# A change to a kernel

A Trainium2 kernel in raw Bass. Each change is traced through the code before it is run; then its result is given, and at the end why.

## The inputs

From the reference program:

~~~python
D_MODEL = 1024
BATCH = 1
SEQ = 2048
DEPTH = 1
DEC_BATCH = 8
DEC_SEQ = 4
PAST_LEN = 2048
PAGE_SIZE = 128
CHUNK = 128
A_GROUPS = 4
A_WIDTH = D_MODEL // 2
A_GROUP_DIM = A_WIDTH // A_GROUPS
HEAD_DIM = 64
B_HEADS = (D_MODEL // 2) // HEAD_DIM
B_KV_HEADS = 2
B_GROUP = B_HEADS // B_KV_HEADS
WINDOW = 128
ROPE_THETA = 10000.0
N_BRANCH = 2
N_GROUPS = 4
EXPERTS_PER_GROUP = 8
N_EXPERTS = N_GROUPS * EXPERTS_PER_GROUP
TOP_K = 2
EXPERT_HIDDEN = D_MODEL // 4
MOE_BLOCK = 128
EPS = 1e-6
Q_WIDTH = B_HEADS * HEAD_DIM
KV_WIDTH = B_KV_HEADS * HEAD_DIM
PROJ_SPLITS = [A_WIDTH, 2 * A_WIDTH, 2 * A_WIDTH + Q_WIDTH, 2 * A_WIDTH + Q_WIDTH + KV_WIDTH, 2 * A_WIDTH + Q_WIDTH + 2 * KV_WIDTH]
PROJ_COLS = 2 * A_WIDTH + Q_WIDTH + 2 * KV_WIDTH + N_BRANCH * D_MODEL
kernel_name = "gated_parallel_chunkmlp_swa_hmoe_step"
_drawn_inputs = setup_inputs
def setup_inputs(seed: int = 0) -> dict:
    key = jax.random.key(seed)
    ks = jax.random.split(key, 32)
    f32 = jnp.float32
    def nrm(k, shape, scale=1.0):
        return jax.random.normal(k, shape, f32) * scale
    L = DEPTH
    D = D_MODEL
    cw = min(WINDOW, PAST_LEN)
    return {
        'x_prompt': nrm(ks[0], (BATCH, SEQ, D)),
        'x_sample': nrm(ks[1], (DEC_BATCH, DEC_SEQ, D)),
        'cache_k': nrm(ks[2], (L, DEC_BATCH, cw, B_KV_HEADS, HEAD_DIM)),
        'cache_v': nrm(ks[3], (L, DEC_BATCH, cw, B_KV_HEADS, HEAD_DIM)),
        'c_prompt': nrm(ks[4], (BATCH, D)),
        'c_sample': nrm(ks[5], (DEC_BATCH, D)),
        'w_ada': nrm(ks[6], (L, D, 6 * D), 0.5 * D ** -0.5),
        'b_ada': nrm(ks[7], (L, 6 * D), 0.02),
        'norm1_g': 1.0 + nrm(ks[8], (L, D), 0.02),
        'w_in': nrm(ks[9], (L, D, PROJ_COLS), D ** -0.5),
        'ln_v_g': 1.0 + nrm(ks[10], (L, A_WIDTH), 0.02),
        'ln_v_b': nrm(ks[11], (L, A_WIDTH), 0.02),
        'w_s': nrm(ks[12], (L, A_GROUPS, CHUNK, CHUNK), CHUNK ** -0.5),
        'b_s': 1.0 + nrm(ks[13], (L, A_GROUPS, CHUNK), 0.02),
        'attn_sinks': nrm(ks[14], (L, B_HEADS), 0.5),
        'w_pa': nrm(ks[15], (L, A_WIDTH, D), A_WIDTH ** -0.5),
        'w_pb': nrm(ks[16], (L, Q_WIDTH, D), Q_WIDTH ** -0.5),
        'w_o': nrm(ks[17], (L, D, D), D ** -0.5),
        'norm2_g': 1.0 + nrm(ks[18], (L, D), 0.02),
        'w_rg': nrm(ks[19], (L, D, N_GROUPS), D ** -0.5),
        'b_rg': nrm(ks[20], (L, N_GROUPS), 0.01),
        'w_re': nrm(ks[21], (L, D, N_EXPERTS), D ** -0.5),
        'b_re': nrm(ks[22], (L, N_EXPERTS), 0.01),
        'w_gate': nrm(ks[23], (L, N_EXPERTS, D, EXPERT_HIDDEN), D ** -0.5),
        'w_up': nrm(ks[24], (L, N_EXPERTS, D, EXPERT_HIDDEN), D ** -0.5),
        'w_down': nrm(ks[25], (L, N_EXPERTS, EXPERT_HIDDEN, D), EXPERT_HIDDEN ** -0.5),
        'normf_g': 1.0 + nrm(ks[26], (D,), 0.02),
    }
def setup_inputs(seed=0):
    import zlib
    import numpy as np
    out = dict(_drawn_inputs(seed))
    spreads = {}
    factors = {'cache_k': 2.884,
     'norm1_g': 2.69,
     'ln_v_g': 2.686,
     'ln_v_b': 2.755,
     'b_s': 8.0,
     'attn_sinks': 63.882,
     'norm2_g': 5.338,
     'b_rg': 8.0,
     'b_re': 8.0,
     'normf_g': 7.669}
    for name, (base, spread) in spreads.items():
        noise = np.random.default_rng([zlib.crc32(name.encode()), seed]).standard_normal(out[name].shape)
        drawn = base * np.exp(spread * noise) if base else spread * noise
        out[name] = __import__('jax').numpy.asarray(drawn.astype(out[name].dtype))
    for name, factor in factors.items():
        out[name] = (out[name] * factor).astype(out[name].dtype)
    return out
~~~

## The kernel

This version passes the check below. Parts that the changes do not touch are left out, as marked.

~~~python
from contextlib import ExitStack
import numpy as np
import concourse.bass as bass
from concourse import mybir
F32 = mybir.dt.float32
F32R = mybir.dt.float32r
I32 = mybir.dt.int32
U32 = mybir.dt.uint32
ALU = mybir.AluOpType
ACT = mybir.ActivationFunctionType
AX_X = mybir.AxisListType.X
P = 128
# ... lines 13 to 18 left out
NT = SEQ // P
# ... lines 20 to 23 left out
NH = 8
# ... lines 25 to 28 left out
NE = N_GROUPS * PER_GROUP
# ... lines 30 to 32 left out
MIX_COLS = 2 * AW + NH * HD + 2 * NKV * HD
# ... lines 34 to 36 left out
REGION = (TOKENS + P - 1) // P * P
MAX_BLOCKS = (2 * TOKENS + NE * P) // P
TABLE = (NE + 1) * REGION + P
ROUTE_STEPS = 18
RING = 4
# ... lines 42 to 47 stand in the diff
    def __init__(self, tile, per):
        self.base, self.n, self.per = tile * per, 0, per
    def next(self):
# ... lines 51 to 55 left out
def constants():
# ... lines 57 to 72 left out
    small = np.zeros((P, 48), np.float32)
# ... lines 74 to 80 left out
def program(nc, a, outs):
    stack = ExitStack()
    with stack:
        def dram(name, shape, dt=F32):
            return nc.dram_tensor(name, shape, dt).ap()
# ... lines 86 to 96 left out
        kept = {
            "counts": stack.enter_context(nc.sbuf_tensor("expert_counts", [P, NE], F32)),
            "ident": stack.enter_context(nc.sbuf_tensor("identity", [P, P], F32)),
            "c_t": stack.enter_context(nc.sbuf_tensor("silu_c_T", [P, KD, 1 + DEC_B], F32)),
        }
        sb, sem = tools(nc, stack)
        kept["tools"] = sb, sem
        kept["small"] = sb("small", [P, 48])
# ... lines 105 to 113 left out
def tools(nc, ctx):
    def sb(name, shape, dt=F32):
        return ctx.enter_context(nc.sbuf_tensor(name, shape, dt))
# ... lines 117 to 128 left out
def banks(nc, ctx, name):
    return [ctx.enter_context(nc.psum_tensor(f"{name}{n}", [P, 512], F32)) for n in range(8)]
def three(pe, out, left, right, first=True, last=True):
    nc_mm = pe.matmul
    nc_mm(out, left[0], right[0], start=first, stop=False)
    nc_mm(out, left[1], right[0], start=False, stop=False)
    return nc_mm(out, left[0], right[1], start=False, stop=last)
def sweep_mixers(nc, a, s, kept, outs):
    k_prompt, v_prompt, k_sample, v_sample, chunk_v = outs[2:]
    with ExitStack() as ctx:
        sb, sem = tools(nc, ctx)
        ps = kept["banks"]
        raws, _, sample_T, first_h = kept["gates"]
        gate_raw = lambda k: raws[k // KD][:, k % KD, :]
        with nc.sbuf_tensor("w_mix_raw", [P, KD, MIX_COLS], F32) as w_raw:
            pass
        w_lo = sb("w_mix_lo", [P, KD, MIX_COLS], F32R)
        with nc.sbuf_tensor("w_ada_slices", [P, KD - 1, 2 * D], F32) as w_ada:
# ... lines 147 to 207 left out
        smp_turned, smp_scored, smp_dve, smp_max, smp_kept = [sem(f"sample_{n}") for n in ("turned", "pe", "dve", "max", "kept")]
        passed = sem("waits_passed")
# ... lines 210 to 221 left out
        chosen = t1[:, :].rearrange("p (j m) -> p j m", j=4)
# ... lines 223 to 239 left out
        def _(sp):
# ... lines 241 to 300 left out
            def ahead(i):
# ... lines 302 to 398 left out
        def _(act):
# ... lines 400 to 433 left out
            def turned(i, m, first):
                act.wait_ge(qk_turned, i + 1)
                nc.scalar.copy(qT[:, :, 0:m], ps[0][:, :].rearrange("p (k m) -> p k m", m=P)[:, :, 0:m]).then_inc(qT_ready, 1)
                if not first:
                    act.wait_ge(k_moved, i)
                nc.scalar.copy(kT[:, 1, 0:m], ps[1][:, 0:m]).then_inc(kT_ready, 1)
# ... lines 440 to 516 left out
        def _(dve):
# ... lines 518 to 589 left out
            def softmax(i, half, first):
# ... lines 591 to 596 left out
                wide = lambda n: mask[:, n, :].unsqueeze(1).to_broadcast([P, 2, P])
# ... lines 598 to 633 left out
                nc.vector.tensor_tensor(pT[:, NH:, :], kept["ident"][:, :].unsqueeze(1).to_broadcast([P, NH, P]),
                                        sc[:, :, P:P + 1].to_broadcast([P, NH, P]), ALU.mult).then_inc(diag_ready, 1)
# ... lines 636 to 753 left out
        def _(pe):
            ident = kept["ident"]
# ... lines 756 to 926 left out
def gate_a(nc, a, s, kept, sem, ps, weights, shared):
    with ExitStack() as ctx:
        sb = lambda name, shape, dt=F32: ctx.enter_context(nc.sbuf_tensor(name, shape, dt))
        w, raw, raw_in, raw_hi, raw_lo, raw_used, sample_T, quarter = weights
        Q = D // 4
# ... lines 932 to 951 left out
        passed = sem("ga_waits_passed")
        shared.update(passed=passed, gated=gated, pa_done=pa_done, pb_done=pb_done, tanhed=tanhed, ma_ready=ma_ready, pb_ready=pb_ready,
                      stored_ma=stored_ma, stored_pb=stored_pb, ada_rows=ada_rows, ada_stored=ada_stored)
# ... lines 955 to 1042 left out
        def on_vector(dve):
# ... lines 1044 to 1162 left out
def gate_b(nc, a, s, kept, sem, ps, weights, shared, small, ready, early, ahead, load_ahead):
    with ExitStack() as ctx:
        sb = lambda name, shape, dt=F32: ctx.enter_context(nc.sbuf_tensor(name, shape, dt))
        KW = 2 * KD
        w, raw, raw_in, raw_hi, raw_lo, raw_used, sample_T, quarter = weights
        Q = D // 4
# ... lines 1169 to 1171 left out
        with nc.sbuf_tensor("ahead_down", [P, DOWN], F32) as ahead_down:
            pass
        hb = sb("h_parts_b", [P, 2 * D], F32R)
        with nc.sbuf_tensor("ahead_T", [P, AHEAD, D], F32) as ahead_T:
# ... lines 1176 to 1189 left out
        before = sb("before", [P, P])
        ones = sb("ones", [P, P])
        half = kept["half"]
        FILL = 3 * TABLE // (2 * P)
        assert 3 * TABLE % (2 * P) == 0 and FILL % 3 == 0 and FILL <= D
        empty = h2T[:, 0:FILL].bitcast(I32)
        tb = sb("rms_b", [P, 8])
        r = sb("route", [P, 256])
        idx8 = sb("route_idx", [P, 8], U32)
# ... lines 1199 to 1205 stand in the diff
        quarters = sb("quarters", [P, P])
        mT_s = sample_T[:, 0:KD, :].rearrange("p k m -> p (k m)")
        wide = lambda m: D if m == P else Q
        pieces = lambda m: [slice(n * 512, (n + 1) * 512) for n in range(2)] if m == P else [slice(0, Q)]
        turned_rows = lambda m, k: slice(k * P, (k + 1) * P) if m == P else slice(k % 2 * P + k // 2 * MS, k % 2 * P + k // 2 * MS + MS)
        is_last = lambda i: isinstance(i, int) and i == NT
        x_rows = lambda i: tg if is_last(i) else x
        is_late = lambda i: isinstance(i, int) and i >= NT - 1
# ... lines 1214 to 1220 left out
        x1_step, x1_ready, x1_sumsq, root = sem("gb_x1_step"), sem("gb_x1"), ready["sumsq"], ready["root"]
        mean, gate1_halved, gate_weighted = ready["mean"], sem("gb_ready_consts"), sem("gb_gated_b")
        h2_step, h2_ready, h2_turned, h2T_ready = sem("gb_h2_step"), sem("gb_h2"), sem("gb_h2_turned"), sem("gb_h2T")
        logits, r_step, g_diff, g_exp, v_diff, v_exp = [sem(f"gb_{n}") for n in ("logits", "r_step", "g_diff", "g_exp", "v_diff", "v_exp")]
        chosen, ranked, slot_ready = sem("gb_chosen"), sem("gb_ranked"), sem("gb_slots")
# ... lines 1226 to 1229 left out
        passed = shared["passed"]
        took, fullest, cells, records, rows = kept["ahead"]
        top, top_i, fields = sb("fullest_counts", [P, 8]), sb("fullest_index", [P, 8], U32), sb("ahead_fields", [P, 12])
        ah_step, ah_vector, ah_scalar, ah_tensor = sem("ah_vector_steps"), sem("ah_vector_done"), sem("ah_scalar_done"), sem("ah_tensor_done")
        records_in, rows_in, a_weights, a_stored = sem("ah_records_in"), sem("ah_rows_in"), sem("ah_w_in"), sem("ah_stored")
        SELECTED, ROWS, H = 1, 2, (3, 4)
        ROWS_T, TANH, HIDDEN_T, RESULT = (1, 2), (3, 5), (4, 7), (6, 8)
        TURNED, GATE_UP, H_TURNED, OUT = (1, 2), (3, 5), (4, 7), (6, 8)
        a_rows, a_rows_T = (ma, pb), [ahead_T[:, n, :] for n in range(AHEAD)]
# ... lines 1239 to 1241 left out
        late_out, late_rows_T = 0, 6
        a_weight = lambda n: records[:, n, 2:3].bitcast(F32)
# ... lines 1244 to 1250 stand in the diff
                nc.scalar.copy(w(0, k), raw(k)).then_inc(raw_hi, 1)
        landed = lambda k: used(k) + 16
        shared["split_gate"] = lambda act: split_weights(act, range(KD))
        def on_sync(sp):
# ... lines 1255 to 1270 left out
            def load_m(i, first=False):
                if not first:
                    sp.wait_ge(merged, i)
                sp.dma_start(ma[:, :], s["ma"][bass.ds((i - 1) * P, P), :]).then_inc(m_in, 16)
                sp.dma_start(pb[:, :], s["pb"][bass.ds((i - 1) * P, P), :]).then_inc(m_in, 16)
            def load_x(i):
                wait_apart(sp, h2_ready, i, passed)
                sp.wait_ge(stored_x1, i * 16)
                sp.dma_start(x[:, :], a["x_prompt"][0, bass.ds((i - 1) * P, P), :]).then_inc(x_in, 16)
            def stores(i, m=P):
                at = lambda rows: rows[bass.ds((i - 1) * P, P), :] if m == P else rows[NT * P:NT * P + MS, :].rearrange("r (j c) -> j r c", j=4)
                sp.wait_ge(x1_ready, i + 1)
                sp.dma_start(at(s["x1"]), x_rows(i)[:, 0:wide(m)]).then_inc(stored_x1, 16)
# ... lines 1284 to 1326 left out
        def on_gpsimd(pool):
# ... lines 1328 to 1343 left out
            table = s["table"].rearrange("(p n c) f -> p n (c f)", p=P, n=2)
# ... lines 1345 to 1357 left out
            def scatter(i, m):
                wait_apart(pool, slot_ready, i + 1, passed)
                at, row = (slots_l, rec_l) if is_last(i) else (slots, rec)
# ... lines 1361 to 1416 left out
                last = nc.tensor.transpose(ps[late_rows_T + k // 4][:, (k % 4) * P:(k % 4 + 1) * P], a_rows[n][:, k * P:(k + 1) * P], kept["ident"][:, :])
# ... lines 1418 to 1431 left out
                last = nc.tensor.transpose(ps[5][:, k * P:(k + 1) * P], a_hidden[:, k * P:(k + 1) * P], kept["ident"][:, :])
# ... lines 1433 to 1440 left out
        ahead.update(store=store_ahead, tanh=tanh_ahead, hidden=hidden_ahead, weigh=weigh_ahead, silu=silu_ahead, turn_hidden=turn_hidden, out=out_ahead)
        def on_scalar(act):
# ... lines 1443 to 1453 left out
            def split(i, m, first=False):
                act.wait_ge(m_turned, i + 1)
                if not first:
                    act.wait_ge(o_done, i)
                for n in range(2):
                    at = slice(n * 512, (n + 1) * 512)
                    last = nc.scalar.copy(mT[0][:, at], ps[2 + n][:, :]) if m == P else None
                (last or nc.scalar.copy(mT_s, ps[2][:, 0:Q])).then_inc(mT_hi, 1)
# ... lines 1462 to 1490 left out
            def frame(i, m=P, m1=P, m2=P, before=P):
                if m1:
                    split(i + 1, m1)
                square(i, m)
                if before:
                    route_groups(i - 1, before)
                    route_pair(i - 1, before)
                if m2:
                    gate(i + 2, m2)
                h2_out(i, m)
                halves_copied(i, m)
# ... lines 1502 to 1505 left out
            def rows_listed():
                act.wait_ge(ah_vector, SELECTED)
                row = act.value_load(cells[0:1, 1:2], min_val=0, max_val=(NE - 1) * REGION)
# ... lines 1509 to 1533 left out
        def on_vector(dve):
# ... lines 1535 to 1546 left out
                nc.vector.tensor_reduce(quarters[:, 0:MS], kept["ident"][:, :].rearrange("p (j r) -> p r j", j=4), AX_X, ALU.add).then_inc(quartered, 1)
# ... lines 1548 to 1550 left out
                nc.vector.tensor_tensor(joins[:, :], kept["ident"][:, 0:NR], kept["ident"][:, P // 2:P // 2 + NR], ALU.add).then_inc(quartered, 1)
# ... lines 1552 to 1563 left out
            def split(i):
                dve.wait_ge(mT_hi, i + 1)
                for n in range(2):
                    at = slice(n * 512, (n + 1) * 512)
                    last = nc.vector.tensor_tensor(mT[1][:, at], ps[2 + n][:, :], mT[0][:, at].bitcast(F32), ALU.subtract)
                last.then_inc(mT_lo, 1)
# ... lines 1570 to 1589 left out
            def route(i, m, between=None):
                c = Count(i, ROUTE_STEPS)
                def step(instruction):
                    instruction.then_inc(r_step, 1)
                    if c.n == 8:
                        wait_apart(dve, r_step, c.next(), passed)
                    else:
                        dve.wait_ge(r_step, c.next())
# ... lines 1598 to 1620 left out
                oh1, oh2, both = r[0:m, 128:160], r[0:m, 160:192], r[0:m, 192:224]
# ... lines 1622 to 1630 left out
            def rank(i, m):
                oh1, oh2 = r[0:m, 128:160], r[0:m, 160:192]
                c = Count(i, 9)
                def step(instruction):
                    instruction.then_inc(k_step, 1)
                    dve.wait_ge(k_step, c.next())
                at, row = (slots_l, rec_l) if is_last(i) else (slots, rec)
# ... lines 1638 to 1660 left out
            def select():
                c = Count(0, 8)
                def step(instruction):
                    instruction.then_inc(ah_step, 1)
                    dve.wait_ge(ah_step, c.next())
                dve.wait_ge(counted, SEEN + 1)
                step(nc.vector.max(top[:, :], kept["counts"][:, :]))
                step(nc.vector.max_index(top_i[:, :], top[:, :], kept["counts"][:, :]))
                step(nc.vector.tensor_copy(fullest[:, 0:1], top_i[:, 0:1]))
                step(nc.vector.tensor_scalar(fullest[:, 1:2], top[:, 0:1], float(AHEAD * P), None, ALU.min))
                step(nc.vector.tensor_scalar(took[:, :], small[:, 0:NE], fullest[:, 0:1], fullest[:, 1:2], ALU.is_equal, ALU.mult))
                step(nc.vector.tensor_copy(cells[:, 0:1], fullest[0:1, 0:1]))
                step(nc.vector.tensor_copy(cells[:, 2:3], took[0:1, 0:1]))
                step(nc.vector.tensor_scalar(fields[:, 0:1], fullest[:, 0:1], float(REGION), None, ALU.mult))
                nc.vector.tensor_copy(cells[:, 1:2], fields[0:1, 0:1]).then_inc(ah_vector, 1)
                c.all()
            def mask_rows():
                c = Count(2, 4)
                def step(instruction):
                    instruction.then_inc(ah_step, 1)
                    dve.wait_ge(ah_step, c.next())
                found, mine = fields[:, 4:8].rearrange("p (n f) -> p n f", n=AHEAD), fields[:, 2:4]
                step(nc.vector.tensor_scalar(fields[:, 2:3], small[:, 40:41], fullest[:, 1:2], None, ALU.is_lt))
                step(nc.vector.tensor_scalar(fields[:, 3:4], small[:, 40:41], float(P), fullest[:, 1:2], ALU.add, ALU.is_lt))
                dve.wait_ge(records_in, 16 * AHEAD)
# ... lines 1686 to 1688 left out
                nc.vector.tensor_scalar(rows[:, :, :], found, float(2 * TOKENS), None, ALU.add).then_inc(ah_vector, 1)
                c.all()
            def frame(i, m=P, m1=P, m2=P, before=P, between=None, within=None):
                split(i + 1)
                norm(i, m, mods if m == P else mods_s)
                if before:
                    route(i - 1, before)
                gate(i + 2, m2)
                if before:
                    rank(i - 1, before)
                if between is not None:
                    between()
                residual(i + 1, m1, mods, within)
            frame(0, m=MS, before=0)
# ... lines 1703 to 1709 stand in the diff
            residual(NT, P, mods)
            route(NT - 1, P, lambda: norm(NT, P, mods))
# ... lines 1712 to 1714 left out
        def on_tensor(pe):
            ident = kept["ident"]
# ... lines 1717 to 1824 left out
            def frame(i, m=P, m1=P, m2=P, before=P):
                if m2:
                    gate(i + 2, m2)
                if m == MS:
                    add_rows()
                    out(i + 1, True)
                turn_h2(i, m)
                if before:
                    rank(i - 1, before)
                if m1 and m2 and m == P:
                    out(i + 1)
                route(i, m)
                if m2:
                    turn_m(i + 2, m2)
                join(i, m)
# ... lines 1840 to 1874 left out
DOWN = 2 * D
# ... lines 1876 to 1880 left out
def load_down(sp, a, ring, e, slot, done):
    ww = ring[:, slot * DOWN:(slot + 1) * DOWN].rearrange("p (k c) -> p k c", k=2)
    sp.dma_start(ww, a["w_down"][0, bass.ds(e, 1), :, :].rearrange("o (k p) d -> p (o k) d", p=P)).then_inc(done, 16)
def list_tables(sb):
    ni = sb("blocks_i", [P, NE], I32)
    f = sb("fields_f", [P, 12])
    lists = sb("block_lists", [1, 3 * P + 3 * NE], I32)
    cells = sb("total_and_rest", [1, 2], I32)
    return ni, f, lists, cells
# ... lines 1890 to 1896 stand in the diff
def gate_places(nc):
    with ExitStack() as ctx:
        split, raws = [], []
        for m in ("gate", "out"):
            with nc.sbuf_tensor(f"w_{m}_raw", [P, KD, D], F32) as w_raw:
                raws.append(w_raw)
            lo, hi = [ctx.enter_context(nc.sbuf_tensor(f"w_{m}_{n}", [P, KD, D], F32R)) for n in ("lo", "hi")]
            split.append((hi, lo))
        sample_T = ctx.enter_context(nc.sbuf_tensor("sample_T", [P, 2 * KD, MS], F32))
        h_parts = ctx.enter_context(nc.sbuf_tensor("h_parts", [P, 2, 2 * D], F32R))
        return raws, split, sample_T, h_parts
def gate_slices(a):
    for k in range(KD):
        yield a["w_in"][0, k * P:(k + 1) * P, GATE_A:GATE_A + D]
    for k in range(4):
# ... lines 1912 to 1947 stand in the diff
        step(nc.vector.tensor_scalar(ni[:, :], ni[:, :], 7, None, ALU.arith_shift_right))
        step(nc.vector.tensor_copy(blocks, ni[:, :]))
# ... lines 1950 to 1998 stand in the diff
    gates = [slot(0)[:, k, :] for k in range(3)]
    rows = [spare[:, k, :] for k in range(NT)] + [slot(1)[:, 0, :]]
# ... lines 2001 to 2006 stand in the diff
        pass
    xT = [[sb(f"gathered_T{n}_{part}", [P, KD, P], F32R) for part in ("hi", "lo")] for n in range(2)]
    wg = ready["split_weights"]
# ... lines 2010 to 2015 left out
    idx = sb("row_tokens", [P, 4, 3], I32)
    rec = sb("row_records", [P, 7, 2], I32)
    quad_rows = sb("quad_records", [P, 3], I32)
    w_in, d_in = ready["w_in"], ready["d_in"]
    w_ready, d_ready = sem("e_w_ready"), sem("e_down_ready")
    idx_in, x_in = [sem(f"e_idx_in{n}") for n in range(4)], (sem("e_x_in0"), sem("e_x_in1"))
# ... lines 2022 to 2025 left out
    down, y_out, stored = sem("e_down"), sem("e_y_out"), (sem("e_stored0"), sem("e_stored1"))
    rec_in = [sem(f"e_rec_in{n}") for n in range(7)]
    gates_in = sem("e_gates_in")
    q_rows_in, q_x_in, q_tensor, q_scalar, q_vector = [sem(f"q_{n}") for n in ("rows_in", "x_in", "tensor_done", "scalar_done", "vector_done")]
# ... lines 2030 to 2035 left out
    sumsq, mean, root, done = ready["sumsq"], ready["mean"], ready["root"], sem("c_done")
# ... lines 2037 to 2046 left out
    passed = ahead["passed"]
# ... lines 2048 to 2050 left out
    TOTAL, REST = 3, 4
    half = lambda slot: {5: 1, 6: 0, 4: 1}.get(slot, slot % 2)
    weight = lambda slot: rec[:, slot, 1:2].bitcast(F32)
    def listed(eng, field, b):
        if field == TOTAL:
# ... lines 2056 to 2061 stand in the diff
    def by_place(eng, field, place, low, high):
        at = 3 * P + field * NE + place
        ap = lists[0:1, at:at + 1] if isinstance(at, int) else lists[0:1, bass.ds(at, 1)]
        return eng.value_load(ap, min_val=low, max_val=high)
    def on_sync(sp):
        def arrived(slot, times):
            sp.wait_ge(w_in[slot], times * 32)
            sp.sem_inc(w_ready, 1)
        def down_arrived(slot, times):
            sp.wait_ge(d_in[slot], times * 16)
            sp.sem_inc(d_ready, 1)
        def last_block(at):
            return by_place(sp, 1, at, 1, MAX_BLOCKS)
        def expert_at(place):
            return by_place(sp, 0, place, 0, NE - 1)
        for e in range(3):
            arrived(e, 1)
        assert RING == 4
        def next_down(n, older):
            wait_apart(sp, down, last_block(n - RING - 2), passed)
# ... lines 2082 to 2090 stand in the diff
            if not first or slot >= 2:
                next_down(n, older)
        wait_apart(sp, x_in[0], 16, passed)
        sp.wait_ge(ready["stored_x1"], 16 * (NT + 1))
        load_down(sp, a, downs, 0, 0, d_in[0])
        wait_apart(sp, *ahead["out_done"], passed)
        load_down(sp, a, downs, 1, 1, d_in[1])
        down_arrived(0, 1)
        wait_apart(sp, x_in[1], 16, passed)
        load_gate_up(sp, a, ring, 3, 3, w_in[3])
        down_arrived(1, 1)
# ... lines 2102 to 2108 stand in the diff
            for slot in range(RING):
                expert(g, slot)
        for slot in range(2):
            arrived(slot + 2, NE // RING)
            down_arrived(slot, NE // RING)
            next_down(NE + slot, slot + 2)
        for slot in (2, 3):
            down_arrived(slot, NE // RING)
        x1, gates = late_rows(ring, ready["spare_rows"])
        fore, total = listed(sp, REST, 0), listed(sp, TOTAL, 0)
# ... lines 2119 to 2123 left out
        sp.dma_start(gates[0], s["ada"][0:1, GATE2 * D:].to_broadcast([P, D])).then_inc(gates_in, 16)
        sp.dma_start(gates[2], a["normf_g"].unsqueeze(0).to_broadcast([P, D])).then_inc(gates_in, 16)
        sp.dma_start(gates[1][0:MS, :], s["ada"][1:1 + DEC_B, GATE2 * D:].unsqueeze(1)
                     .to_broadcast([DEC_B, DEC_T, D])).then_inc(gates_in, 16)
        sp.dma_start(x1(NT, MS), s["x1"][NT * P:NT * P + MS, :]).then_inc(gates_in, 16)
        wait_apart(sp, stored[0], fore * 16 + 48, passed)
        wait_apart(sp, stored[1], total // 2 * 16, passed)
# ... lines 2131 to 2141 left out
        for slot in range(4):
            wait_apart(sp, idx_in[slot], (fore * 2 + 2 + (8 - slot)) // 4 * 16, passed)
            wait_apart(sp, rec_in[slot], (fore * 2 + 2 + (4 - slot)) // 4 * 16, passed)
    def on_gpsimd(pool):
        pool.wait_ge(ready["stored_x1"], 16 * (NT + 1))
        pool.wait_ge(ready["stored_h2"], 16 * (NT + 1))
        def gather(b, slot, landed, first=False):
            if not first:
                wait_apart(pool, x_turned, b - 1, passed)
            wait_apart(pool, idx_in[slot], landed, passed)
# ... lines 2152 to 2154 left out
        def scatter(b, slot):
            wait_apart(pool, y_out, b + 1, passed)
            pool.indirect_dma_start(out=s["y2"], out_offset=bass.IndirectOffsetOnAxis(ap=rec[:, slot, 0:1].bitcast(U32), axis=0),
                                    in_=y[:, half(slot), :], in_offset=None,
                                    bounds_check=2 * TOKENS - 1, oob_is_err=False).then_inc(stored[half(slot)], 16)
        def step(b, slot, landed):
            gather(b + 2, (slot + 2) % 4, landed)
# ... lines 2162 to 2176 stand in the diff
                step(q * 4 + 1, 1, q * 16 + 16)
                with pool.If(q * 4 + 2 < fore * 2 + 2):
# ... lines 2179 to 2181 left out
        wait_apart(pool, q_rows_in, 16 * QUAD, passed)
        pool.indirect_dma_start(out=xg[:, 0, :], out_offset=None, in_=s["h2"],
                                in_offset=bass.IndirectOffsetOnAxis(ap=quad_rows[:, 0:1].bitcast(U32), axis=0),
                                bounds_check=TOKENS - 1, oob_is_err=False).then_inc(q_x_in, 16)
        for n, slot in enumerate(LAST):
            scatter(fore * 2 + 2 + n - 1, slot)
        wait_apart(pool, q_scalar, Q_Y, passed)
        pool.indirect_dma_start(out=s["y2"], out_offset=bass.IndirectOffsetOnAxis(ap=quad_rows[:, 1:2].bitcast(U32), axis=0),
                                in_=y[:, 0, :], in_offset=None,
                                bounds_check=2 * TOKENS - 1, oob_is_err=False).then_inc(stored[0], 16)
# ... lines 2192 to 2200 left out
        wait_apart(pool, stored[0], fore * 16 + 48, passed)
        wait_apart(pool, stored[1], fore * 16 + 32, passed)
    def on_scalar(act):
# ... lines 2204 to 2212 stand in the diff
        def turned(b, slot, more=True):
            par = slot % 2
            act.wait_ge(x_turned, b + 1)
            if not isinstance(b, int) or b > 1:
                act.wait_ge(gu, b - 1)
            for n in range(2):
                last = nc.scalar.copy(xT[par][0][:, 4 * n:4 * n + 4, :], ps[n][:, :].rearrange("p (k m) -> p k m", m=P))
            last.then_inc(xT_hi, 1)
            if more:
                tokens(b + 4, slot)
        def weights(b, par, parts=(0, 1)):
# ... lines 2224 to 2229 left out
            for n in parts:
                nc.scalar.copy(wg[par][0][:, n * HG:(n + 1) * HG], ring[:, bass.ds(slot * GU + n * HG, HG)]).then_inc(w_hi, 1)
# ... lines 2232 to 2234 left out
        def hidden(b, par):
            act.wait_ge(h_turned, b + 1)
            if not isinstance(b, int) or b > 0:
                act.wait_ge(down, b)
            nc.scalar.activation(hT[0][:, :], ps[4][:, 0:P], ACT.Copy, scale=0.5)
            nc.scalar.activation(hT_rest[:, :], ps[4][:, P:2 * P], ACT.Copy, scale=0.5).then_inc(hT_ready, 1)
        def down_high(b):
            need, slot = listed(act, 1, b), listed(act, 0, b)
            act.wait_ge(d_ready, need)
            if not isinstance(b, int) or b > 0:
                act.wait_ge(down, b)
            nc.scalar.copy(wd[0][:, :], downs[:, bass.ds(slot * DOWN, D)]).then_inc(d_hi, 1)
        def weigh(b, slot, landed, before):
            act.wait_ge(down, b + 1)
            if before is not None:
                act.wait_ge(stored[half(slot)], before)
# ... lines 2251 to 2254 left out
        act.wait_ge(ready["o_done"], NT + 1)
        act.wait_ge(w_ready, 1)
        for n in range(2):
# ... lines 2258 to 2285 stand in the diff
            silu(b, par)
            turned(b + 1, (slot + 1) % 4)
            weights(b + 2, par, (0,))
            weigh(b - 1, (slot - 1) % 4, landed, before)
            hidden(b, par)
            down_high(b)
            weights(b + 2, par, (1,))
            records(b + 1, (slot + 1) % 4)
# ... lines 2294 to 2344 left out
    def on_vector(dve):
        def turned(b, par):
            dve.wait_ge(xT_hi, b + 1)
            for n in range(2):
                last = nc.vector.tensor_tensor(xT[par][1][:, 4 * n:4 * n + 4, :], ps[n][:, :].rearrange("p (k m) -> p k m", m=P),
                                               xT[par][0][:, 4 * n:4 * n + 4, :].bitcast(F32), ALU.subtract)
            last.then_inc(xT_lo, 1)
# ... lines 2352 to 2372 left out
        def step(b, par):
            silu(b, par)
            turned(b + 1, 1 - par)
            weights(b + 1, 1 - par, (1,))
            weights(b + 2, par, (0,))
            hidden_low(b)
            down_low(b)
# ... lines 2380 to 2392 left out
        fore = listed(dve, REST, 0)
# ... lines 2394 to 2441 left out
    def on_tensor(pe):
        ident = kept["ident"]
# ... lines 2444 to 2482 left out
        def step(b, par, n):
            gate_up(b, par)
            turn(b + 1, 1 - par, n)
            out(b - 1, 1 - par)
            turn_h(b, par)
# ... lines 2488 to 2536 left out
        fore = listed(pe, REST, 0)
# ... lines 2538 to 2581 left out
def finish(nc, a, s, kept, outs):
    with ExitStack() as ctx:
        sb, sem = kept["tools"]
        ps = kept["banks"]
        small = kept["small"]
        ready = {n: sem(n) for n in ("o_done", "scattered", "counted", "stored_x1", "stored_h2", "lists")}
        ready.update((n, sem(f"rms_{n}")) for n in ("sumsq", "mean", "root"))
        ready["w_in"], ready["d_in"] = [sem(f"e_w_in{n}") for n in range(RING)], [sem(f"e_down_in{n}") for n in range(RING)]
        ready["rms"] = kept["rms"]
        ahead = {}
        *listing, list_vector, list_tensor = list_blocks(nc, kept, sem, ps, small, ready, ahead)
        late = {}
        def early(sp, first, last):
# ... lines 2595 to 2602 left out
        with ExitStack() as gates:
            gates.enter_context(nc.sbuf_tensor("place_of_gates", [P, 4 * KD * D + 2 * KD * MS], F32))
            raws, split, sample_T, _ = kept["gates"]
# ... lines 2606 to 2611 left out
            b = gate_b(nc, a, s, kept, sem, ps, weights, shared, small, ready, early, ahead, load_ahead)
        late["ring"] = sb("expert_gate_up", [P, RING * GU])
        with nc.sbuf_tensor("late_x1", [P, NT, D], F32) as ready["spare_rows"]:
# ... lines 2615 to 2617 left out
        e = experts(nc, a, s, kept, sb, sem, ps, late["ring"], downs, listing, ready, outs, ahead)
# ... lines 2619 to 2636 left out
        def _(dve):
            g[3](dve)
            b[3](dve)
            ahead["silu"](dve, 0)
            list_vector(dve)
            e[3](dve)
        @block.tensor
# ... lines 2644 to 2652 stand in the diff
        "w_down", "normf_g"]
_OUTS = [(1, SEQ, D), (DEC_B, DEC_T, D), (1, 1, WIN, NKV, HD), (1, 1, WIN, NKV, HD), (1, DEC_B, DEC_T, NKV, HD),
         (1, DEC_B, DEC_T, NKV, HD), (1, DEC_B, DEC_T, AW)]
def kernel(**inputs):
# ... lines 2657 to 2662 left out
    for n, v in arrays.items():
        a[n.split("_", 1)[1]] = nc.dram_tensor(n, v.shape, mybir.dt.from_np(v.dtype), kind="ExternalInput").ap()
# ... lines 2665 to 2668 left out
~~~

## The check

Each version is built for the chip and then run in the instruction-level simulator with its race detector on. The run must end, and the outputs must be finite and agree with the reference within bounds. A version can fail by a data race, a semaphore race, a deadlock, NaN or inf, wrong values, a read of memory that it has not written, or a refusal by the build. The simulator fills memory that was never written with NaN and refuses most reads of bytes that still belong to an earlier tile. The race detector takes semaphore waits and drains, with what follows from them, as order. Queue order serves between TensorE's matmuls and transposes, except in the row-tile case below; on another engine it does not order a compute instruction's write after an earlier compute instruction's read, whatever the distance. It also counts as data races, when nothing orders them, two engines on one PSUM bank and 32-partition quadrant, reads included; two matmuls from different row tiles of one tiling mode into one bank and quadrant; and two Pool instructions in which different Q7 cores both read or both write the same 16 partitions, the cores being counted from each operand's start partition. A wait on an engine's compute instruction covers its earlier compute instructions. Most reads of SBUF or PSUM bytes last written under another tensor's name are refused, padding included.

## Change 1, to the kernel above

~~~diff
--- before.py
+++ after.py
@@ -42,6 +42,7 @@
 AHEAD = 2
 QUAD = 4
 FIXED = RING
+WORK = FIXED + 2 * NE
 SEEN = NT - 3
 SHIFT1, SCALE1, GATE1, SHIFT2, SCALE2, GATE2 = range(6)
 class Count:
@@ -1199,7 +1200,7 @@
         slots, slots_l = [sb(f"route_slots{n}", [P, 2], U32) for n in ("", "_last")]
         rec, rec_l = [sb(f"slot_record{n}", [P, 2, 3], I32) for n in ("", "_last")]
         idf = sb("token_ids_f", [P, 1])
-        with nc.sbuf_tensor("list_work", [P, 12, 2 * NE], F32) as ready["list_work"]:
+        with nc.sbuf_tensor("list_work", [P, 12, WORK], F32) as ready["list_work"]:
             pass
         mods_s = sb("mod_b_sample", [P, 3, Q])
         ma_s, pb_s = sb("ma_b_sample", [P, Q]), sb("pb_b_sample", [P, Q])
@@ -1244,7 +1245,7 @@
         gate_up_ahead = lambda k: ahead["ring"][:, 3 * GU + k * 2 * EH:3 * GU + (k + 1) * 2 * EH]
         down_ahead = lambda k, n: ahead_down[:, k * D + n * 512:k * D + (n + 1) * 512]
         assert AHEAD == 2
-        ahead.update(down=ahead_down, selected=(ah_vector, SELECTED), w_in=a_weights, turned=(ah_tensor, TURNED[1]), out_done=(ah_tensor, OUT[1]), stored=a_stored, passed=passed)
+        ahead.update(down=ahead_down, selected=(ah_vector, SELECTED), w_in=a_weights, turned=(ah_tensor, TURNED[1]), rows_masked=(ah_vector, ROWS), out_done=(ah_tensor, OUT[1]), stored=a_stored, passed=passed)
         def split_weights(act, ks):
             for k in ks:
                 act.wait_ge(raw_in[k], landed(k))
@@ -1703,7 +1704,10 @@
             frame(1, before=MS)
             with dve.Fori(2, NT - 2) as i:
                 frame(i)
-            frame(NT - 2, between=select, within=lambda: split(NT))
+            def listing_begun():
+                select()
+                ahead["prepare"](dve)
+            frame(NT - 2, between=listing_begun, within=lambda: split(NT))
             route(NT - 2, P, mask_rows)
             norm(NT - 1, P, mods)
             rank(NT - 2, P)
@@ -1890,7 +1894,7 @@
 def ahead_tables(sb):
     took = sb("slots_taken_ahead", [P, NE])
     fullest = sb("fullest_expert", [P, 2])
-    cells = sb("ahead_cells", [1, 4], I32)
+    cells = sb("ahead_cells", [1, 4 + FIXED], I32)
     records = sb("ahead_records", [P, AHEAD, 3], I32)
     rows = sb("ahead_rows", [P, AHEAD, 2], I32)
     return took, fullest, cells, records, rows
@@ -1912,36 +1916,50 @@
         yield a["w_pa"][0, k * P:(k + 1) * P, :]
 def list_blocks(nc, kept, sem, ps, small, ready, ahead):
     ni, f, lists, cells = kept["lists"]
-    took = kept["ahead"][0]
+    took, first_rows = kept["ahead"][0], kept["ahead"][2][:, 4:4 + FIXED]
     step_done, listed, moved = sem("l_step"), sem("l_listed"), sem("l_moved")
     SLOTS_IN_QUAD = P // QUAD
     END = NE * REGION
-    def on_vector(dve):
-        count = [0]
-        work = ready["list_work"]
+    ROW, PLACE, WHO, ENDS, BASE, BLOCKS, THERE, ZERO, TEMP = range(9)
+    fixed, first, second = slice(0, FIXED), slice(FIXED, FIXED + NE), slice(FIXED + NE, WORK)
+    count = [0]
+    def step_on(dve):
         def step(instruction):
             count[0] += 1
             instruction.then_inc(step_done, 1)
             dve.wait_ge(step_done, count[0])
+        return step
+    def places():
+        work = ready["list_work"]
+        return work, work[:, TEMP, 0:NE], work[:, TEMP, NE:2 * NE], work[:, TEMP + 1, 0:NE], work[:, TEMP + 1, NE:2 * NE], \
+            work[:, TEMP + 2, 0:NE], work[:, TEMP + 2, NE:NE + 8], work[:, ROW, 0:NE]
+    def prepare(dve):
+        step = step_on(dve)
+        work, n, blocks, order, key, left, top, early = places()
         number, experts_row = small[:, 40:41], small[:, 0:NE]
-        both = lambda n: work[:, n, :].rearrange("p (h e) -> p h e", h=2)
+        both = lambda at: work[:, at, FIXED:WORK].rearrange("p (h e) -> p h e", h=2)
         twice = lambda row: row.unsqueeze(1).to_broadcast([P, 2, NE])
-        ONE, ROW, PLACE, WHO, ENDS, BASE, BLOCKS, THERE, ZERO, TEMP = range(10)
-        first, second = slice(0, NE), slice(NE, 2 * NE)
-        starts, mine, temps = ZERO, TEMP, work[:, TEMP:TEMP + 3, :]
-        n, blocks = work[:, TEMP, first], work[:, TEMP, second]
-        order, key = work[:, TEMP + 1, first], work[:, TEMP + 1, second]
-        left, top = work[:, TEMP + 2, first], work[:, TEMP + 2, NE:NE + 8]
         step(nc.vector.memset(work[:, ZERO, :], 0.0))
-        step(nc.vector.memset(work[:, ONE, :], 1.0))
+        step(nc.vector.memset(work[:, BLOCKS, fixed], 1.0))
+        step(nc.vector.memset(work[:, THERE, fixed], 1.0))
         step(nc.vector.tensor_copy(both(WHO), twice(experts_row)))
+        step(nc.vector.tensor_copy(work[:, WHO, fixed], experts_row[:, 0:FIXED]))
         step(nc.vector.scalar_tensor_tensor(out=both(BASE), in0=both(WHO), scalar=float(REGION), in1=twice(took[:, :]), op0=ALU.mult, op1=ALU.add))
-        step(nc.vector.tensor_scalar(work[:, BASE, first], work[:, BASE, first], float(-END), None, ALU.add))
-        step(nc.vector.tensor_scalar(work[:, BASE, second], work[:, BASE, second], float(SLOTS_IN_QUAD - END), None, ALU.add))
-        step(nc.vector.tensor_scalar(order, experts_row, float(FIXED), -1.0e6, ALU.is_lt, ALU.mult))
-        step(nc.vector.tensor_tensor(order, order, experts_row, ALU.subtract))
-        step(nc.vector.tensor_scalar(f[:, 9:10], number, float(P), None, ALU.mult))
+        step(nc.vector.tensor_copy(work[:, BASE, fixed], work[:, BASE, FIXED:2 * FIXED]))
+        step(nc.vector.tensor_scalar(work[:, BASE, FIXED:2 * FIXED], work[:, BASE, FIXED:2 * FIXED], float(P), None, ALU.add))
+        step(nc.vector.tensor_scalar(work[:, BASE, second], work[:, BASE, second], float(SLOTS_IN_QUAD), None, ALU.add))
+        step(nc.vector.tensor_copy(first_rows, work[0:1, BASE, fixed]))
+        step(nc.vector.tensor_scalar(work[:, PLACE, fixed], experts_row[:, 0:FIXED], float(NE - 1), None, ALU.subtract))
+        step(nc.vector.tensor_scalar(early, experts_row, float(FIXED), None, ALU.is_lt))
+        step(nc.vector.scalar_tensor_tensor(out=order, in0=early, scalar=-1.0e6, in1=experts_row, op0=ALU.mult, op1=ALU.subtract))
+        step(nc.vector.tensor_scalar(f[:, 9:10], number, float(P), float(-END), ALU.mult, ALU.add))
         step(nc.vector.tensor_scalar(f[:, 10:11], number, float(NE - 1), None, ALU.subtract))
+    def on_vector(dve):
+        step = step_on(dve)
+        work, n, blocks, order, key, left, top, early = places()
+        number = small[:, 40:41]
+        starts, mine = ZERO, ZERO
+        all_of = lambda at: work[:, at, :].unsqueeze(1)
         dve.wait_ge(ready["counted"], NT + 1)
         step(nc.vector.scalar_tensor_tensor(out=n, in0=kept["counts"][:, :], scalar=float(P - 1), in1=took[:, :], op0=ALU.add, op1=ALU.subtract))
         step(nc.vector.tensor_copy(ni[:, :], n))
@@ -1950,49 +1968,49 @@
         step(nc.vector.scalar_tensor_tensor(out=left, in0=blocks, scalar=float(-P), in1=n, op0=ALU.mult, op1=ALU.add))
         step(nc.vector.scalar_tensor_tensor(out=key, in0=left, scalar=float(-NE), in1=order, op0=ALU.mult, op1=ALU.add))
         step(nc.vector.max(top, key))
-        step(nc.vector.tensor_scalar(work[:, THERE, second], key, top[:, QUAD - 1:QUAD], None, ALU.is_ge))
         chosen = work[:, THERE, second]
+        step(nc.vector.tensor_scalar(chosen, key, top[:, QUAD - 1:QUAD], None, ALU.is_ge))
         step(nc.vector.scalar_tensor_tensor(out=order, in0=left, scalar=float(SLOTS_IN_QUAD - 1), in1=chosen, op0=ALU.is_le, op1=ALU.mult))
+        step(nc.vector.tensor_tensor(order, order, early, ALU.add))
         step(nc.vector.scalar_tensor_tensor(out=n, in0=blocks, scalar=1.0, in1=order, op0=ALU.max, op1=ALU.subtract))
         step(nc.vector.tensor_tensor(work[:, BLOCKS, second], n, chosen, ALU.mult))
         step(nc.vector.tensor_tensor(work[:, BLOCKS, first], n, work[:, BLOCKS, second], ALU.subtract))
         step(nc.vector.tensor_scalar(work[:, THERE, first], chosen, -1.0, 1.0, ALU.mult, ALU.add))
         step(nc.vector.tensor_tensor_scan(work[:, ENDS, :], work[:, BLOCKS, :], work[:, ZERO, :], 0.0, ALU.add, ALU.add))
-        step(nc.vector.tensor_tensor_scan(work[:, PLACE, :], work[:, THERE, :], work[:, ZERO, :], 0.0, ALU.add, ALU.add))
-        step(nc.vector.tensor_scalar(work[:, PLACE, :], work[:, PLACE, :], float(NE), None, ALU.subtract))
+        step(nc.vector.tensor_tensor_scan(work[:, PLACE, FIXED:WORK], work[:, THERE, FIXED:WORK], work[:, ZERO, FIXED:WORK], 0.0, ALU.add, ALU.add))
+        step(nc.vector.tensor_scalar(work[:, PLACE, FIXED:WORK], work[:, PLACE, FIXED:WORK], float(NE), None, ALU.subtract))
+        step(nc.vector.tensor_copy(cells[:, 0:1], work[0:1, ENDS, WORK - 1:WORK]))
+        step(nc.vector.tensor_scalar(cells[:, 1:2], cells[:, 0:1], 3, None, ALU.subtract))
+        step(nc.vector.tensor_scalar(cells[:, 1:2], cells[:, 1:2], 1, None, ALU.arith_shift_right))
         step(nc.vector.tensor_tensor(work[:, starts, :], work[:, ENDS, :], work[:, BLOCKS, :], ALU.subtract))
         step(nc.vector.scalar_tensor_tensor(out=work[:, ROW, :], in0=work[:, starts, :], scalar=float(-P), in1=work[:, BASE, :], op0=ALU.mult, op1=ALU.add))
         step(nc.vector.tensor_scalar(work[:, starts, :], work[:, starts, :], number, None, ALU.is_le))
-        step(nc.vector.scalar_tensor_tensor(out=work[:, BLOCKS, :], in0=work[:, ENDS, :], scalar=number, in1=work[:, starts, :], op0=ALU.is_gt, op1=ALU.mult))
-        step(nc.vector.tensor_tensor(temps, work[:, ONE:ONE + 3, :], work[:, BLOCKS, :].unsqueeze(1).to_broadcast([P, 3, 2 * NE]), ALU.mult))
-        step(nc.vector.tensor_reduce(f[:, 0:3], temps, AX_X, ALU.add))
+        step(nc.vector.scalar_tensor_tensor(out=work[:, mine, :], in0=work[:, ENDS, :], scalar=number, in1=work[:, starts, :], op0=ALU.is_gt, op1=ALU.mult))
+        step(nc.vector.tensor_tensor(work[:, TEMP:TEMP + 2, :], work[:, ROW:ROW + 2, :], all_of(mine).to_broadcast([P, 2, WORK]), ALU.mult))
+        step(nc.vector.tensor_reduce(f[:, 0:1], work[:, mine, :], AX_X, ALU.add))
+        step(nc.vector.tensor_reduce(f[:, 1:3], work[:, TEMP:TEMP + 2, :], AX_X, ALU.add))
         step(nc.vector.tensor_scalar(f[:, 3:4], f[:, 2:3], float(NE - 1), None, ALU.add))
         step(nc.vector.tensor_scalar(f[:, 4:5], f[:, 2:3], float(NE), None, ALU.add))
         step(nc.vector.scalar_tensor_tensor(out=f[:, 5:6], in0=f[:, 0:1], scalar=f[:, 9:10], in1=f[:, 1:2], op0=ALU.mult, op1=ALU.add))
-        nc.vector.tensor_scalar(f[:, 5:6], f[:, 5:6], float(END), None, ALU.add).then_inc(listed, 1)
+        step(nc.vector.tensor_scalar(f[:, 5:6], f[:, 5:6], float(END), None, ALU.add))
+        step(nc.vector.scalar_tensor_tensor(out=work[:, ENDS, :], in0=work[:, BLOCKS, :], scalar=0.0, in1=work[:, ENDS, :], op0=ALU.is_gt, op1=ALU.mult))
         step(nc.vector.scalar_tensor_tensor(out=work[:, BLOCKS, :], in0=work[:, PLACE, :], scalar=f[:, 10:11], in1=work[:, THERE, :],
                                             op0=ALU.is_equal, op1=ALU.mult))
-        step(nc.vector.tensor_tensor(temps, work[:, WHO:WHO + 3, :], work[:, BLOCKS, :].unsqueeze(1).to_broadcast([P, 3, 2 * NE]), ALU.mult))
-        step(nc.vector.tensor_reduce(f[:, 6:9], temps, AX_X, ALU.add))
-        nc.vector.tensor_scalar(f[:, 8:9], f[:, 8:9], float(END - SLOTS_IN_QUAD), None, ALU.add).then_inc(listed, 1)
-        step(nc.vector.tensor_copy(cells[:, 0:1], work[0:1, ENDS, 2 * NE - 1:2 * NE]))
-        step(nc.vector.tensor_scalar(cells[:, 1:2], cells[:, 0:1], 3, None, ALU.subtract))
-        step(nc.vector.tensor_scalar(cells[:, 1:2], cells[:, 1:2], 1, None, ALU.arith_shift_right))
+        step(nc.vector.tensor_tensor(work[:, TEMP:TEMP + 3, :], work[:, WHO:WHO + 3, :], all_of(BLOCKS).to_broadcast([P, 3, WORK]), ALU.mult))
+        step(nc.vector.tensor_reduce(f[:, 6:9], work[:, TEMP:TEMP + 3, :], AX_X, ALU.max))
+        nc.vector.tensor_scalar(f[:, 8:9], f[:, 8:9], float(SLOTS_IN_QUAD), None, ALU.subtract).then_inc(listed, 1)
         ahead["silu"](dve, 1)
         dve.wait_ge(moved, 1)
-        step(nc.vector.tensor_copy(lists[:, 0:3 * P], ps[4][0:1, 0:3 * P]))
+        step(nc.vector.tensor_copy(lists[:, :], ps[7][0:1, 0:3 * P + 3 * NE]))
         nc.vector.tensor_scalar(lists[:, 0:P], lists[:, 0:P], RING - 1, None, ALU.bitwise_and).then_inc(ready["lists"], 1)
-        dve.wait_ge(moved, 2)
-        nc.vector.tensor_copy(lists[:, 3 * P:], ps[7][0:1, 0:3 * NE]).then_inc(ready["lists"], 1)
     def on_tensor(pe):
         pe.wait_ge(listed, 1)
-        for k in range(3):
-            last = nc.tensor.matmul(ps[4][0:1, k * P:(k + 1) * P], f[:, 3 + k:4 + k], kept["ident"][:, :], start=True, stop=True)
+        for k in range(6):
+            wide = P if k < 3 else NE
+            at = k * P if k < 3 else 3 * P + (k - 3) * NE
+            last = nc.tensor.matmul(ps[7][0:1, at:at + wide], f[:, 3 + k:4 + k], kept["ident"][:, 0:wide], start=True, stop=True)
         last.then_inc(moved, 1)
-        pe.wait_ge(listed, 2)
-        for k in range(3):
-            last = nc.tensor.matmul(ps[7][0:1, k * NE:(k + 1) * NE], f[:, 6 + k:7 + k], kept["ident"][:, 0:NE], start=True, stop=True)
-        last.then_inc(moved, 1)
+    ahead["prepare"] = prepare
     return lists, cells, on_vector, on_tensor
 def late_rows(ring, spare):
     slot = lambda n: ring[:, n * GU:(n + 1) * GU].rearrange("p (k d) -> p k d", d=D)
@@ -2001,6 +2019,7 @@
     return (lambda at, m: rows[at][0:m, :]), gates
 def experts(nc, a, s, kept, sb, sem, ps, ring, downs, listing, ready, outs, ahead):
     lists, count_cells = listing
+    first_rows = kept["ahead"][2][:, 4:4 + FIXED]
     HG = GU // 2
     xg = sb("gathered", [P, 2, D])
     with nc.sbuf_tensor("quad_T", [P, KD, P], F32) as quad_T:
@@ -2056,6 +2075,10 @@
             return eng.value_load(count_cells[:, 0:1], min_val=NE - QUAD, max_val=MAX_BLOCKS)
         if field == REST:
             return eng.value_load(count_cells[:, 1:2], min_val=(NE - QUAD) // 2 - 2, max_val=PAIRS - 2)
+        if isinstance(b, int) and b < FIXED:
+            if field == 2:
+                return eng.value_load(first_rows[0:1, b:b + 1], min_val=0, max_val=TABLE - P)
+            return (b, b + 1)[field]
         at = field * P + b
         ap = lists[0:1, at:at + 1] if isinstance(at, int) else lists[0:1, bass.ds(at, 1)]
         return eng.value_load(ap, min_val=(0, 1, 0)[field], max_val=(RING - 1, NE, TABLE - P)[field])
@@ -2082,9 +2105,9 @@
             load_down(sp, a, downs, expert_at(n - 2), older, d_in[older])
         def expert(g, slot, first=False):
             n, older = g * RING + slot, (slot - 2) % RING
-            if not first or slot:
+            if not first or slot >= 2:
                 arrived(older, g + slot // 2)
-            if not first or slot >= 2:
+            if not first:
                 down_arrived(slot, g)
             wait_apart(sp, w_lo, last_block(n - RING) * 2, passed)
             load_gate_up(sp, a, ring, expert_at(n), slot, w_in[slot])
@@ -2102,7 +2125,10 @@
         wait_apart(sp, ahead["stored"], 16 * AHEAD, passed)
         load_down(sp, a, downs, 2, 2, d_in[2])
         load_down(sp, a, downs, 3, 3, d_in[3])
-        sp.wait_ge(ready["lists"], 2)
+        arrived(3, 1)
+        for slot in (2, 3):
+            down_arrived(slot, 1)
+        sp.wait_ge(ready["lists"], 1)
         for slot in range(RING):
             expert(1, slot, first=True)
         with sp.Fori(2, NE // RING) as g:
@@ -2162,15 +2188,15 @@
             scatter(b - 1, (slot - 1) % 4)
         pool.wait_ge(*ahead["turned"])
         gather(0, 0, 16, True)
-        pool.wait_ge(ready["lists"], 1)
         gather(1, 1, 16, True)
         ahead["store"](pool, 0)
         gather(2, 2, 16)
         ahead["store"](pool, 1)
-        fore = listed(pool, REST, 0)
         step(1, 1, 16)
         step(2, 2, 32)
         step(3, 3, 32)
+        pool.wait_ge(ready["lists"], 1)
+        fore = listed(pool, REST, 0)
         with pool.Fori(1, QUADS) as q:
             with pool.If(q * 4 < fore * 2 + 2):
                 step(q * 4, 0, q * 16 + 16)
@@ -2204,9 +2230,6 @@
         def tokens(b, slot):
             row = listed(act, 2, b)
             act.dma_start(idx[:, slot, :], s["table"][bass.ds(row, P), :]).then_inc(idx_in[slot], 16)
-        def first_tokens():
-            taken = act.value_load(kept["ahead"][2][0:1, 2:3], min_val=0, max_val=AHEAD * P)
-            act.dma_start(idx[:, 0, :], s["table"][bass.ds(taken, P), :]).then_inc(idx_in[0], 16)
         def records(b, slot):
             row = listed(act, 2, b)
             act.dma_start(rec[:, slot, :], s["table"][bass.ds(row, P), 1:3]).then_inc(rec_in[slot], 16)
@@ -2258,28 +2281,30 @@
             nc.scalar.copy(wg[0][0][:, n * HG:(n + 1) * HG], ring[:, n * HG:(n + 1) * HG]).then_inc(w_hi, 1)
         ahead["hidden"](act, 0)
         act.wait_ge(ready["scattered"], 32 * (NT + 1))
-        first_tokens()
+        act.wait_ge(*ahead["rows_masked"])
+        for n in range(2):
+            tokens(n, n)
         ahead["tanh"](act, 1)
-        act.wait_ge(ready["lists"], 1)
-        tokens(1, 1)
         ahead["weigh"](act, 0)
         ahead["hidden"](act, 1)
-        for n in range(2, 4):
+        for n in range(2, FIXED):
             tokens(n, n)
-        turned(0, 0)
+        turned(0, 0, False)
         weights(1, 1)
         ahead["weigh"](act, 1)
         for n in range(2):
             records(n, n)
-        act.wait_ge(ready["lists"], 2)
-        for c in range(QUAD):
-            row = by_place(act, 2, NE - QUAD + c, 0, TABLE - P)
-            act.dma_start(quad_rows[c * (P // QUAD):(c + 1) * (P // QUAD), :], s["table"][bass.ds(row, P // QUAD), :]).then_inc(q_rows_in, 16)
-        turned(1, 1)
+        turned(1, 1, False)
         silu(0, 0)
         hidden(0, 0)
         down_high(0)
         weights(2, 0)
+        act.wait_ge(ready["lists"], 1)
+        for n in range(2):
+            tokens(FIXED + n, n)
+        for c in range(QUAD):
+            row = by_place(act, 2, NE - QUAD + c, 0, TABLE - P)
+            act.dma_start(quad_rows[c * (P // QUAD):(c + 1) * (P // QUAD), :], s["table"][bass.ds(row, P // QUAD), :]).then_inc(q_rows_in, 16)
         fore = listed(act, REST, 0)
         def step(b, slot, landed, before):
             par = slot % 2
@@ -2644,9 +2669,9 @@
         def _(pe):
             g[4](pe)
             b[4](pe)
-            list_tensor(pe)
             ahead["out"](pe, 0)
             ahead["turn_hidden"](pe, 1)
+            list_tensor(pe)
             e[4](pe)
 _INS = ["x_prompt", "x_sample", "cache_k", "cache_v", "c_prompt", "c_sample", "w_ada", "b_ada", "norm1_g", "w_in", "ln_v_g",
         "ln_v_b", "w_s", "b_s", "attn_sinks", "w_pa", "w_pb", "w_o", "norm2_g", "w_rg", "b_rg", "w_re", "b_re", "w_gate", "w_up",
~~~

### Trace

1. Hunks in order.
   - `WORK = 4 + 64 = 68`; `list_work` becomes [P,12,68].
   - `rows_masked=(ah_vector, ROWS)` is added.
   - Vector runs `prepare` after `select` in `frame(NT - 2)`.
   - `ahead_cells` becomes [1,8], with `first_rows` = columns 4:8.
   - `list_blocks` is split into `prepare` and `on_vector`. It gains four fixed entries and 6 matmuls into `ps[7]`; `ready["lists"]` now ends at 1.
   - `listed` returns constants or `first_rows` for b < 4.
   - SP moves `arrived(3,1)` and `down_arrived(2..3,1)` ahead of the lists wait.
   - Pool waits for lists after `step(3,3,32)`.
   - ACT issues tokens 0 to 3 before lists, then tokens 4, 5 and the quads after.
   - PE runs `list_tensor` after `out(0)` and `turn_hidden(1)`.

2. Does the larger and earlier-written `list_work` damage live bytes? It is released at once, so `mods_s` ([P,3,Q], 3072 bytes) and then `ma_s` lie over it. Size is 12*68*4 = 3264 bytes. The highest row used is TEMP+2 = 10, ending at 11*272 = 2992, inside `mods_s`. The printed use is `norm(i, m, mods if m == P else mods_s)`, sample only, in `frame(0, m=MS, ...)`. `prepare` runs in `frame(NT - 2)`, long after, behind many Vector waits. Later printed calls use `mods`. The `early` and `order` values left in rows 0 and 9 therefore survive until the list is made.

3. Is `prepare` complete before its inputs and readers? In `select`, `took` is a waited `step`. `prepare` uses `step_done`, and its shared `count` continues into `on_vector`; the block calls `b[3](dve)` before `list_vector(dve)`. `mask_rows` raises `ah_vector` to 2 afterwards. ACT's `act.wait_ge(*ahead["rows_masked"])` thus orders its load of `first_rows`. Those cells are 4:8, while the earlier loads read cells 0 and 1.

4. The fixed entries. `BLOCKS[fixed]=THERE[fixed]=1`; `PLACE[fixed] = -31..-28`; BASE fixed copies e*REGION+took before experts 0..3 of `first` get +P.
   - p=0: ENDS=1, start=0, one entry; f2=-31, f3=0, f4=1; f5 = -END + BASE0 + END = BASE0.
   - p=3: slot 3, need 4, row BASE3. This matches `(b, b + 1)[field]` and `first_rows`.
   - p=4, expert 0 having two blocks: starts=4, ROW = -512+BASE0+128; plus 512 gives BASE0+128, slot 0, need 1. Correct.
   - p past the total: f0=f1=0, so f5=END, the spare region.

5. Is an expert counted twice? `n = max(blocks,1) - order`, and `order` gains `early`. Expert 0 with count 0 gives 1-1 = 0 further blocks beside its fixed one, as one block before. `early` keys are near -1e6, so none is `chosen` while 28 others compete. The total stays the same, so `fore` does too.

6. Places 0..3 now match two entries, fixed and first. `ALU.max` replaces the sum: WHO is equal, and ENDS is the larger after `BLOCKS > 0` masking. With no extras, place 1 yields 2; with extras, it yields their end. Could a masked ENDS of 0 break `last_block`, whose minimum is 1? Quad places 28..31 may have zero blocks. SP asks at most `last_block(NE - 1 - RING)` = 27, and `next_down(NE+1)` asks place 27. Places 4..27 have at least one block. Quad BASE is e*REGION+took+32, less 32, the right row; all values are far below 2^24.

7. In-place rows. `starts` and `mine` share ZERO, but both scans that read ZERO are earlier, and the combine is elementwise in its own row. `early` lies in ROW, which is rewritten after its last use. TEMP:TEMP+2 is overwritten only after n, blocks and order are finished. WHO, ENDS, BASE are rows 2,3,4 and are contiguous. Every element of 0:68 is written before `all_of` reads.

8. PSUM. The outputs cover 384+96 = 480 fp32 columns, within bank 7's 512. Each matmul is a complete one with `start=True`. The Trainium skill's PSUM page says such a flag clears bits and not data, so earlier columns stay. Bank 7 last held the turned rows (`late_rows_T` 6); their readers precede gate/up 1, hence `turn_hidden(1)`. The DVE copy `lists[:, :]` has equal 480 widths. Does a later PE write overtake this read? The expert's first `gate_up(0)` needs `xT_lo`, which Vector signals after `list_vector`. The banks of `ahead["out"](pe, 1)` and of the expert's output are in omitted lines.

9. Deadlock by the PE move? Vector raises `listed`, then `silu(1)` waits for ACT's tanh 1. ACT reaches tanh 1 after hidden 0, scattered, rows_masked and two token DMAs. PE does out 0, then `turn_hidden(1)` after silu 1, then `list_tensor`. Vector then gets `moved` = 1. None of these needs `ready["lists"]`. ACT's `turned(0)` needs PE after the list, and Pool's gather 0 needs `turned` and idx_in. This chain has no cycle.

10. Pool and ACT. Gather 2 waits x_turned 1; `store(1)` needs ACT's weigh 1, after `turned(0,0,False)` and `weights(1,1)`. `step(2,2,32)` makes gather 4 wait idx_in[0]=32; ACT sends it after lists. Could tokens 4 overwrite idx slot 0 under gather 0? ACT has passed x_turned 1, and slot 1 is covered by x_turned 2. Token DMAs keep their number: turned(0) and turned(1) dropped 4 and 5, and the new loop issues them. Step 1 then requests token 6 as before. The closing idx_in formulas still hold.

11. SP. Before lists, w_ready reaches 4 and d_ready 4. With `first`, slots 0 and 1 have no arrived; slots 2,3 do arrived(0,2), arrived(1,2). Formerly slot 1 did arrived(3,1), now hoisted, and the downs likewise. Expert 0 extras need w_ready only 1, and their slot is reloaded only after `last_block(0)`.

12. Gather 1 loses the lists wait; what did x_in[1] imply for the load of ring slot 3, where ahead gate/up weights lie? `wait_apart(sp, *ahead["out_done"], passed)` stands earlier and means ah_tensor 8, past gate/up 1 at 5. The xg half and idx slot 1 are also written sooner. Their neighbours in memory cannot be fully placed from the printed lines. ACT's xT write stays behind x_turned, hence behind `listed`, after the last work read.

13. Remaining waits on `ready["lists"]` in omitted Vector and PE lines: a wait for 2 would hang, but none is printed. All printed ones ask for 1.

14. Weighing: no fault follows from the printed lines. The riskiest new access is ACT's early `first_rows` load and the table DMA it addresses; `act.wait_ge(*ahead["rows_masked"])` with the scattered wait before it closes that. The residual risk is an overlap or wait in omitted lines. The forecast is a pass.

Verdict before the run: it passes the check (chance of passing: 72 in 100).

### Result

The version passed the check. It also gave the right result on a Trainium2 chip.

## Why change 1 passed

A near version produced NaN or inf:

~~~text
NonfiniteError: weighted_rows has 48128 nan elements, 18.359375%
~~~

From that version to this one:

~~~diff
--- before.py
+++ after.py
@@ -1947,4 +1947,5 @@
         step(nc.vector.scalar_tensor_tensor(out=both(BASE), in0=both(WHO), scalar=float(REGION), in1=twice(took[:, :]), op0=ALU.mult, op1=ALU.add))
         step(nc.vector.tensor_copy(work[:, BASE, fixed], work[:, BASE, FIXED:2 * FIXED]))
+        step(nc.vector.tensor_scalar(work[:, BASE, FIXED:2 * FIXED], work[:, BASE, FIXED:2 * FIXED], float(P), None, ALU.add))
         step(nc.vector.tensor_scalar(work[:, BASE, second], work[:, BASE, second], float(SLOTS_IN_QUAD), None, ALU.add))
         step(nc.vector.tensor_copy(first_rows, work[0:1, BASE, fixed]))
@@ -1997,5 +1998,6 @@
                                             op0=ALU.is_equal, op1=ALU.mult))
         step(nc.vector.tensor_tensor(work[:, TEMP:TEMP + 3, :], work[:, WHO:WHO + 3, :], all_of(BLOCKS).to_broadcast([P, 3, WORK]), ALU.mult))
-        nc.vector.tensor_reduce(f[:, 6:9], work[:, TEMP:TEMP + 3, :], AX_X, ALU.max).then_inc(listed, 1)
+        step(nc.vector.tensor_reduce(f[:, 6:9], work[:, TEMP:TEMP + 3, :], AX_X, ALU.max))
+        nc.vector.tensor_scalar(f[:, 8:9], f[:, 8:9], float(SLOTS_IN_QUAD), None, ALU.subtract).then_inc(listed, 1)
         ahead["silu"](dve, 1)
         dve.wait_ge(moved, 1)
~~~

The easiest thing to break is the row arithmetic. Experts 0 to 3 now have a fixed block at `BASE` and any further blocks in `first`, so those must begin 128 rows on. The added `float(P)` line on `work[:, BASE, FIXED:2 * FIXED]` does this after the fixed bases are copied. At place 4, expert 0 gets -512 + BASE0 + 128 + 512 = BASE0 + 128.

For the four quad experts, `second` bases stand 32 rows on, for their ordinary blocks. The quad itself must start 32 rows earlier, so `f[:, 8:9]` has `SLOTS_IN_QUAD` subtracted.

The near version lacked both lines. Further blocks of experts 0 to 3 repeated the fixed block's rows and missed the tail. Each quad read 32 rows too late and missed its first rows. Slots left out are never scattered to `y2`. The deciding rule comes from the code: each routed slot must fall in some block. The NaN count fits a miss: 48128 is 47 rows of 1024, and 18.359375% of 262144, or 256 rows. The line that declares `weighted_rows` is left out, so that its unwritten rows are those of `y2` is inferred. Which missing line gave those 47 is not pinned; likely both lose rows. Each alone is not run.

The trace in hindsight. The forecast was right. Step 4 decided it with step 6: it worked out BASE0+128 for the further block and +32 less 32 for the quad, the two facts that the near version lacks. The pass settles, for the simulator, the doubts in steps 8, 12 and 13 on later writers of bank 7, neighbours in memory and unseen waits on `ready["lists"]`; those steps, and the `xT_lo` order in step 8, rested on left-out lines.

To carry over. When a block list gives some entries a fixed first block or a shifted base, work out the start row of the first block, the next block and the tail piece for one expert of each kind, and check that together they cover every slot.
